# A change to a kernel

A Trainium2 kernel in Tile. Each change is traced through the code before it is run; then its result is given, and at the end why.

## The inputs

From the reference program:

~~~python
D_MODEL = 1024
BATCH = 1
SEQ = 512
DEPTH = 2
EPS = 1e-6
GLA_HEADS = 4
GLA_DV = D_MODEL // (2 * GLA_HEADS)
GLA_DK = GLA_DV // 2
GLA_RANK = 16
GLA_GATE_NORM = 16.0
GLA_CHUNK = 64
DSA_HEADS = 4
DSA_DH = D_MODEL // (2 * DSA_HEADS)
IDX_HEADS = 8
IDX_DIM = 64
TOPK_MAX = 256
Q_BLOCK = 128
RET_HEADS = 4
RET_DK = D_MODEL // RET_HEADS
RET_DV = 2 * RET_DK
RET_CHUNK = 64
ROPE_BASE = 10000.0
D_FF = ((8 * D_MODEL + 3 * 256 - 1) // (3 * 256)) * 256
EVEN_SPLITS = (GLA_HEADS * GLA_DK,
               GLA_HEADS * GLA_DK,
               GLA_HEADS * GLA_DV,
               GLA_RANK,
               GLA_HEADS * GLA_DV,
               DSA_HEADS * DSA_DH,
               DSA_DH,
               DSA_DH,
               IDX_HEADS * IDX_DIM,
               IDX_DIM,
               IDX_HEADS)
EVEN_IN = sum(EVEN_SPLITS)
EVEN_MIX = GLA_HEADS * GLA_DV + DSA_HEADS * DSA_DH
ODD_IN = sum(ODD_SPLITS)
ODD_MIX = RET_HEADS * RET_DV
def setup_inputs(seed: int = 0) -> dict:
    key = jax.random.key(seed)
    ks = jax.random.split(key, 20)
    ne = (DEPTH + 1) // 2
    no = DEPTH // 2
    f32 = jnp.float32
    def dense(k, shape, fan_in):
        return jax.random.normal(k, shape, f32) * (fan_in ** -0.5)
    def gain(k, shape):
        return 1.0 + 0.02 * jax.random.normal(k, shape, f32)
    return {
        "x": jax.random.normal(ks[0], (BATCH, SEQ, D_MODEL), f32),
        "even_attn_norm": gain(ks[1], (ne, D_MODEL)),
        "even_w_in": dense(ks[2], (ne, D_MODEL, EVEN_IN), D_MODEL),
        "even_gla_wa2": dense(ks[3], (ne, GLA_RANK, GLA_HEADS * GLA_DK), GLA_RANK),
        "even_gla_ba2": 0.1 * jax.random.normal(ks[4], (ne, GLA_HEADS * GLA_DK), f32),
        "even_gla_norm": gain(ks[5], (ne, GLA_DV)),
        "even_w_out": dense(ks[6], (ne, EVEN_MIX, D_MODEL), EVEN_MIX),
        "odd_attn_norm": gain(ks[7], (no, D_MODEL)),
        "odd_w_in": dense(ks[8], (no, D_MODEL, ODD_IN), D_MODEL),
        "odd_ret_norm": gain(ks[9], (no, RET_DV)),
        "odd_w_out": dense(ks[10], (no, ODD_MIX, D_MODEL), ODD_MIX),
        "ffn_norm": gain(ks[11], (DEPTH, D_MODEL)),
        "ffn_w_gate": dense(ks[12], (DEPTH, D_MODEL, D_FF), D_MODEL),
        "ffn_w_up": dense(ks[13], (DEPTH, D_MODEL, D_FF), D_MODEL),
        "ffn_w_down": dense(ks[14], (DEPTH, D_FF, D_MODEL), D_FF),
        "final_norm": gain(ks[15], (D_MODEL,)),
    }
def setup_inputs(seed=0):
    import zlib
    import numpy as np
    out = dict(_drawn_inputs(seed))
    spreads = {}
    factors = {'even_gla_norm': 4.155,
     'odd_attn_norm': 2.999,
     'odd_ret_norm': 6.169,
     'ffn_norm': 2.68,
     'final_norm': 2.864}
    for name, (base, spread) in spreads.items():
        noise = np.random.default_rng([zlib.crc32(name.encode()), seed]).standard_normal(out[name].shape)
        drawn = base * np.exp(spread * noise) if base else spread * noise
        out[name] = __import__('jax').numpy.asarray(drawn.astype(out[name].dtype))
    for name, factor in factors.items():
        out[name] = (out[name] * factor).astype(out[name].dtype)
    return out
~~~

## The kernel

This version passes the check below.

~~~python
from contextlib import ExitStack
import numpy as np
import concourse.bass as bass
import concourse.tile as tile
from concourse import mybir
from concourse._compat import with_exitstack
F32 = mybir.dt.float32
F32R = mybir.dt.float32r
U8 = mybir.dt.uint8
AF = mybir.ActivationFunctionType
ALU = mybir.AluOpType
AX = mybir.AxisListType
P = 128
T = 512
D = 1024
KT = D // P
NT = T // P
EPS = 1e-6
GH, GDK, GDV, CH = 4, 64, 128, 64
NCH = T // CH
IH, IDIM = 8, 64
TOPK = 128
DH = 128
RH, RDK, RDV = 4, 256, 512
DFF = 2816
NF = DFF // P
FBLK = ((0, 6), (6, 12), (12, 18), (18, 22))
NQ = (NF - 2) // 2
NDOWN = (0, 0, 3, 3, 2, 3, 3, 2, 3, 3)
NEG = -3.0e38
MARK = -3.3e38
WB = 4
ALL = slice(0, T)
HALF = (slice(0, T // 2), slice(T // 2, T))
NHALF = 3
SIDE = (2, 2, 4, 4, 3, 3, 3, 3, 3, 3, 3, 3)
SM_EVEN, SM_ODD, SM_F0, SM_F1, SM_FIN, SM_GLA, SM_RET, SM_BA2, SM_N = 0, 8, 16, 24, 32, 40, 41, 45, 47
@with_exitstack
def trunk(ctx: ExitStack, tc: tile.TileContext, a, out):
    nc = tc.nc
    PS = bass.MemoryType.PSUM
    kp = ctx.enter_context(tc.tile_pool(name="kp", bufs=1))
    sp = ctx.enter_context(tc.tile_pool(name="sp", bufs=8))
    cp = ctx.enter_context(tc.tile_pool(name="cp", bufs=1))
    wp = ctx.enter_context(tc.tile_pool(name="wp", bufs=3))
    tp = ctx.enter_context(tc.tile_pool(name="tp", bufs=8))
    accp = ctx.enter_context(tc.tile_pool(name="accp", bufs=4, space=PS))
    auxp = ctx.enter_context(tc.tile_pool(name="auxp", bufs=4, space=PS))
    def acc():
        return accp.tile([P, 512], F32, tag="acc", name="acc")
    def aux():
        return auxp.tile([P, 512], F32, tag="aux", name="aux")
    def tt_(name, dt=F32, n=512):
        return tp.tile([P, n], dt, tag="t", name=name)
    def st(name, n=8):
        return sp.tile([P, n], F32, tag="s", name=name)
    sched = [a["we"][j] for j in range(23)] + [a["weo"][j] for j in range(8)]
    def block_of(i):
        return next(b for b, (b0, b1) in enumerate(FBLK) if b0 <= 2 * i + 2 < b1)
    def ffn_events():
        ev = [("P1", 0), ("P2", 0)]
        todo = []
        for i in range(NQ):
            first = i > 0 and block_of(i) != block_of(i - 1)
            if first:
                todo += [("D", block_of(i) - 1, n) for n in range(KT)]
            after = ("P5", "P2", "P3") if first else ("P7", "P1", "P2")
            n = NDOWN[i]
            for name, j in (("P7", i), ("P6", i), ("P1", i + 1), ("P5", i), ("P2", i + 1), ("P3", i), ("Q4", i)):
                if j < NQ:
                    ev.append((name, j))
                if name in after and n:
                    ev.append(todo.pop(0))
                    n -= 1
        return ev + todo
    EVENTS = ffn_events()
    def ffn_sched(l):
        for f in range(2):
            sched.append(a["wgu"][l, f, 0])
            sched.append(a["wgu"][l, f, 1])
        quads = [{} for _ in range(NQ)]
        def load(q, nm, src, own):
            q[nm] = state["fp"].tile([P, 1024], F32, tag="q", name="q", bufs=5) if own else wtile()
            nc.sync.dma_start(q[nm], src)
        def first(name, i):
            q, w = quads[i], a["wq"][l, i]
            if name == "P1":
                load(q, "a11", w[0, 0], True)
            elif name == "P2":
                load(q, "a12", w[0, 1], True)
            elif name == "P7":
                load(q, "a21", w[1, 0], False)
                q["s3"] = wtile()
                nc.vector.tensor_add(q["s3"], q["a11"], q["a21"])
            elif name == "P6":
                load(q, "a22", w[1, 1], True)
                nc.vector.tensor_add(q["a21"], q["a21"], q["a22"])
                nc.vector.tensor_add(q["a11"], q["a21"], q["a11"])
            elif name == "P3":
                nc.vector.tensor_add(q["a12"], q["a12"], q["a11"])
        part = {"P1": "a11", "P2": "a12", "P7": "s3", "P6": "a11", "P5": "a21", "P3": "a12", "Q4": "a22"}
        for e in EVENTS:
            if e[0] == "D":
                b0, b1 = FBLK[e[1]]
                sched.append(a["wd"][l, e[2], :, b0 * P:b1 * P])
            else:
                sched.append((lambda e=e: first(*e), lambda e=e: quads[e[1]][part[e[0]]]))
        b0, b1 = FBLK[-1]
        for n in range(KT):
            sched.append(a["wd"][l, n, :, b0 * P:b1 * P])
    ffn_sched(0)
    for h in range(RH):
        sched += [a["wo"][h, j] for j in range(4)]
        if h:
            sched += [a["woo"][h - 1, j] for j in range(4)]
        sched += [a["wo"][h, j] for j in range(4, 12)]
    sched += [a["woo"][RH - 1, j] for j in range(4)]
    ffn_sched(1)
    ready = []
    state = {"i": 0, "a": 0, "lo": "v"}
    AHEAD = 2
    def wtile():
        return wp.tile([P, 1024], F32, tag="w", name="w", bufs=WB)
    def parts(shift=0):
        return tuple(wp.tile([P, 1088], F32R, tag=nm, name=nm)[:, shift:shift + 1024] for nm in ("wh", "wl"))
    def wtiles():
        return (wtile(),) + parts()
    def lo_sub(o, x, h):
        (nc.vector if state["lo"] == "v" else nc.gpsimd).tensor_sub(o, x, h.bitcast(F32))
    def prepare():
        if state["i"] >= len(sched):
            return
        i = state["i"]
        state["i"] += 1
        state["a"] = max(state["a"], i)
        while state["a"] < min(i + 2, len(sched)):
            if isinstance(sched[state["a"]], tuple):
                sched[state["a"]][0]()
            state["a"] += 1
        if isinstance(sched[i], tuple):
            w, n = sched[i][1](), 1024
            wh, wl = parts(16)
        else:
            n = sched[i].shape[-1]
            w, wh, wl = wtiles()
            nc.sync.dma_start(w[:, :n], sched[i])
        nc.scalar.activation(wh[:, :n], w[:, :n], AF.Copy)
        lo_sub(wl[:, :n], w[:, :n], wh[:, :n])
        ready.append((wh, wl))
    def slab():
        while len(ready) <= AHEAD and state["i"] < len(sched):
            prepare()
        return ready.pop(0)
    def mm3(ps, ops, start=True, stop=True, skip=False):
        n = len(ops)
        for i, (lh, ll, rh, rl) in enumerate(ops):
            nc.tensor.matmul(ps, lh, rh, start=start and i == 0, stop=False, skip_group_check=skip)
            nc.tensor.matmul(ps, lh, rl, start=False, stop=False, skip_group_check=skip)
            nc.tensor.matmul(ps, ll, rh, start=False, stop=stop and i == n - 1, skip_group_check=skip)
    def split(h, l, src):
        nc.scalar.activation(h, src, AF.Copy)
        nc.vector.tensor_sub(l, src, h.bitcast(F32))
    onest = tt_("onest", n=P)
    nc.gpsimd.memset(onest, 1.0)
    onesr = kp.tile([P, P], F32R, name="onesr")
    nc.scalar.activation(onesr, onest, AF.Copy)
    onesm = onesr.bitcast(F32)
    ones = onesm[:, 0:1]
    epst = kp.tile([P, 1], F32, name="epst")
    nc.gpsimd.memset(epst, EPS)
    scr = kp.tile([P, 1], F32, name="scr")
    nc.scalar.activation(scr, ones, AF.Abs_reciprocal_sqrt)
    sm = kp.tile([P, SM_N], F32, name="sm")
    X = [cp.tile([P, T], F32, name=f"x{k}") for k in range(KT)]
    XH = [None] * KT
    XL = [None] * KT
    W0 = [wtiles(), wtiles()]
    state["i"] = 2
    nc.sync.dma_start(sm, a["sm"])
    for k in range(KT):
        nc.sync.dma_start(X[k], a["xT"][k])
        if k % 2 == 0:
            s = slice(k * P, (k + 2) * P)
            for i in range(2):
                nc.sync.dma_start(W0[i][0][:, s], sched[i][:, s])
    ident = kp.tile([P, P], F32, name="ident")
    nc.sync.dma_start(ident, a["ident"])
    def prep(k, g0):
        XH[k] = cp.tile([P, T], F32R, tag=f"xh{k}", name="xh")
        XL[k] = cp.tile([P, T], F32R, tag=f"xl{k}", name="xl")
        g = sm[:, g0 + k:g0 + k + 1]
        nc.scalar.activation(XH[k], X[k], AF.Copy, scale=g)
        nc.vector.scalar_tensor_tensor(XL[k], X[k], g, XH[k].bitcast(F32), op0=ALU.mult, op1=ALU.subtract)
    def addsq(k, accsq):
        if k == 0:
            nc.scalar.activation(accsq, X[k], AF.Square)
        else:
            sq = tt_("sq")
            nc.scalar.activation(sq, X[k], AF.Square)
            nc.gpsimd.tensor_add(accsq, accsq, sq)
    def new_accsq():
        return cp.tile([P, T], F32, tag="accsq", name="accsq")
    def inv_sqrt(out, sums, dim, c, y):
        nc.scalar.activation(y, sums, AF.Abs_reciprocal_sqrt, scale=1.0 / dim, bias=epst)
        nc.vector.scalar_tensor_tensor(c, sums, EPS * dim, y, op0=ALU.add, op1=ALU.mult)
        nc.vector.scalar_tensor_tensor(c, c, -0.5 / dim, y, op0=ALU.mult, op1=ALU.mult)
        nc.vector.scalar_tensor_tensor(out, c, 1.5, y, op0=ALU.add, op1=ALU.mult)
    def rstd(sqs, dim):
        n = len(sqs) * NT
        ps = aux()
        for i, group in enumerate(sqs):
            for t in range(NT):
                for j, s in enumerate(group):
                    nc.tensor.matmul(ps[:, i * NT + t:i * NT + t + 1], s[:, t * P:(t + 1) * P], ones,
                                     start=j == 0, stop=j == len(group) - 1)
        v, y, o = (st(nm)[:, :n] for nm in ("v", "y", "o"))
        inv_sqrt(o, ps[:, :n], dim, v, y)
        return o
    def bcast(rt, i):
        ps = aux()
        for t in range(NT):
            nc.tensor.transpose(ps[:, t * P:(t + 1) * P],
                                rt[:, i * NT + t:i * NT + t + 1].to_broadcast([P, P]), ident)
        return ps
    def norm_b(sq, dim, out):
        ps = aux()
        h, l = tt_("nh", F32R), tt_("nl", F32R)
        split(h, l, sq)
        nc.tensor.matmul(ps, onesr, h, start=True, stop=False)
        nc.tensor.matmul(ps, onesr, l, start=False, stop=True)
        c, y = tt_("c"), tt_("y")
        inv_sqrt(out, ps, dim, c, y)
        return out
    def new_rb():
        return cp.tile([P, T], F32, tag="rb", name="rb")
    def layer_rstd(group):
        rt = rstd([group], D)
        ps = bcast(rt, 0)
        rb = new_rb()
        nc.scalar.activation(rb, ps, AF.Copy)
        return rt, rb
    def proj_b():
        wh, wl = slab()
        ps = acc()
        mm3(ps, [(wh[:, k * P:(k + 1) * P], wl[:, k * P:(k + 1) * P], XH[k], XL[k]) for k in range(KT)])
        return ps
    def proj_a():
        pv = [acc() for _ in range(NT)]
        for j in range(4):
            wh, wl = slab()
            for t in range(NT):
                ts_ = slice(t * P, (t + 1) * P)
                mm3(pv[t], [(XH[2 * j + kk][:, ts_], XL[2 * j + kk][:, ts_], wh[:, kk * 512:kk * 512 + 512],
                             wl[:, kk * 512:kk * 512 + 512]) for kk in range(2)], start=j == 0, stop=j == 3)
        return pv
    def out_proj(ys, final=None, between=None, late=False):
        def ops(w, n, ks):
            cols = [slice((n % 2 * 4 + k) * P, (n % 2 * 4 + k + 1) * P) for k in range(4)]
            return [(w[0][:, cols[k]], w[1][:, cols[k]], ys[k][0], ys[k][1]) for k in ks]
        early = []
        if late:
            for n2 in range(2):
                w = slab()
                for n in (2 * n2, 2 * n2 + 1):
                    ps = acc()
                    mm3(ps, ops(w, n, range(3)), stop=False)
                    early.append((w, ps))
        for n in range(KT):
            if n < len(early):
                w, ps = early[n]
                mm3(ps, ops(w, n, [3]), start=False)
            else:
                if n % 2 == 0:
                    w = slab()
                ps = acc()
                mm3(ps, ops(w, n, range(4)))
            nc.vector.tensor_add(X[n], X[n], ps)
            if final is not None:
                final(n)
            if between is not None:
                between(n)
    ps_misc, ps_iq0 = acc(), acc()
    for k in range(KT):
        prep(k, SM_EVEN)
        if k % 2 == 0:
            s = slice(k * P, (k + 2) * P)
            for w, wh, wl in W0:
                nc.scalar.activation(wh[:, s], w[:, s], AF.Copy)
                nc.vector.tensor_sub(wl[:, s], w[:, s], wh[:, s].bitcast(F32))
        for ps, (w, wh, wl) in zip((ps_misc, ps_iq0), W0):
            mm3(ps, [(wh[:, k * P:(k + 1) * P], wl[:, k * P:(k + 1) * P], XH[k], XL[k])], start=k == 0, stop=k == KT - 1)
    accsq = new_accsq()
    for k in range(KT):
        addsq(k, accsq)
    ev = ExitStack()
    ep = ev.enter_context(tc.tile_pool(name="ep", bufs=1))
    def et(name, tag, dt=F32, n=512):
        return ep.tile([P, n], dt, tag=tag, name=name)
    def et4(name, tag, dt=F32):
        return ep.tile([P, 4, 512], dt, tag=tag, name=name)
    IQ = [ps_iq0, proj_b()]
    rt, rb = layer_rstd([accsq])
    cneg = ep.tile([P, T], F32, name="cneg")
    nc.gpsimd.memset(cneg[:, :T - P], 0.0)
    nc.sync.dma_start(cneg[:, T - P:], a["cneg"])
    gmask = kp.tile([P, P], U8, name="gmask")
    gmf = tt_("gmf", n=P)
    nc.sync.dma_start(gmf, a["gmask"])
    nc.vector.tensor_copy(gmask, gmf)
    wa2 = et("wa2", "sc1", n=GH * GDK)
    nc.sync.dma_start(wa2[64:80], a["wa2"])
    smask = et("smask", "dvl")
    nc.gpsimd.memset(smask, 1.0)
    nc.gpsimd.memset(smask[:, ::CH], 0.0)
    misc = et("misc", "dvh")
    nc.vector.tensor_mul(misc, ps_misc, rb)
    ikh, ikl = et("ikh", "dkh", F32R), et("ikl", "dkl", F32R)
    for hf in (slice(0, 64), slice(64, 128)):
        nc.scalar.activation(ikh[hf], misc[0:64], AF.Copy)
    for hf in (slice(0, 64), slice(64, 128)):
        nc.vector.tensor_sub(ikl[hf], misc[0:64], ikh[0:64].bitcast(F32))
    ps = aux()
    for t in range(NT):
        nc.tensor.transpose(ps[:, t * IH:(t + 1) * IH], misc[96:96 + IH, t * P:(t + 1) * P],
                            ident[96:96 + IH, 96:96 + IH])
    iw = kp.tile([P, NT * IH], F32, name="iw")
    nc.vector.tensor_scalar(iw, ps[:, :NT * IH], IH ** -0.5, None, op0=ALU.mult)
    iqs = [et4("iqa", "big0", F32R), et4("iqb", "big1", F32R)]
    lo_, hi_ = slice(0, 64), slice(64, 128)
    def iq_evac(i, ps):
        q = tt_("iq")
        nc.vector.tensor_mul(q, ps, rb)
        A, B = iqs[0][:, i, :], iqs[1][:, i, :]
        nc.scalar.activation(A[lo_], q[lo_], AF.Copy)
        nc.scalar.activation(B[hi_], q[hi_], AF.Copy)
        nc.vector.tensor_sub(A[hi_], q[lo_], A[lo_].bitcast(F32))
        nc.vector.tensor_sub(B[lo_], q[hi_], B[hi_].bitcast(F32))
    iq_evac(0, IQ[0])
    iq_evac(1, IQ[1])
    for i in range(2, 4):
        iq_evac(i, proj_b())
    WK = {}
    SELN = {0: cneg[:, T - P:]}
    def scores(i, heads):
        n = (i + 1) * P
        if i not in WK:
            WK[i] = et("sc", f"sc{i}", n=n)
        sc = WK[i]
        for h in heads:
            q = iqs[h % 2][:, h // 2, i * P:(i + 1) * P]
            ps = aux()
            nc.tensor.matmul(ps[:, :n], q, ikh[:, :n], start=True, stop=False)
            nc.tensor.matmul(ps[:, :n], q, ikl[:, :n], start=False, stop=True)
            r = tt_("relu")
            nc.scalar.activation(r[:, :n], ps[:, :n], AF.Relu, scale=IDIM ** -0.5)
            nc.vector.scalar_tensor_tensor(sc, r[:, :n], iw[:, i * IH + h:i * IH + h + 1],
                                           cneg[:, T - n:] if h == 0 else sc, op0=ALU.mult, op1=ALU.add)
    def topk():
        for i in (3, 2, 1):
            sc = WK[i]
            for r in range(TOPK // 8):
                m = sp.tile([P, 8], F32, tag="m8", name="m8", bufs=2)
                nc.vector.max(m, sc)
                nc.vector.match_replace(sc, m, sc, MARK)
                yield
            nc.vector.tensor_scalar(sc, sc, -3.2e38, NEG, op0=ALU.is_gt, op1=ALU.mult)
            SELN[i] = sc
            yield
    tk = topk()
    def rounds(n):
        for _ in range(n):
            next(tk, None)
    state["lo"] = "p"
    scores(3, range(0, 4))
    ck = et4("ck", "ck")
    cum, KTL = [ck[:, 0, :], ck[:, 1, :]], [ck[:, 2, :], ck[:, 3, :]]
    DEC = []
    AZ, MN = [], []
    for p in range(2):
        pz = aux()
        nc.tensor.matmul(pz, wa2[64:80, p * P:(p + 1) * P], misc[64:80], start=True, stop=True)
        b = sm[:, SM_BA2 + p:SM_BA2 + p + 1]
        az, mn = tt_("az"), tt_("mn")
        nc.scalar.activation(az, pz, AF.Abs, bias=b)
        nc.vector.tensor_scalar(mn, pz, b, 0.0, op0=ALU.add, op1=ALU.min)
        AZ.append(az)
        MN.append(mn)
    for az in AZ:
        nc.scalar.activation(az, az, AF.Exp, scale=-1.0)
    for az in AZ:
        nc.scalar.activation(az, az, AF.Ln, bias=1.0)
    for p in range(2):
        nc.gpsimd.tensor_sub(MN[p], MN[p], AZ[p])
        nc.vector.tensor_tensor_scan(cum[p], smask, MN[p], 0.0, op0=ALU.mult, op1=ALU.add)
    scores(3, range(4, 8))
    qz = et4("qz", "qz")
    for h in range(GH):
        nc.gpsimd.memset(qz[hi_ if h % 2 == 0 else lo_, h, :], 0.0)
    for p in range(2):
        ps = proj_b()
        eq = tt_("eq")
        nc.scalar.activation(eq, cum[p], AF.Exp, scale=1.0 / 16)
        q = tt_("q")
        nc.vector.tensor_mul(q, ps, rb)
        for hh, s in enumerate((lo_, hi_)):
            nc.vector.scalar_tensor_tensor(qz[s, 2 * p + hh, :], q[s], GDK ** -0.5, eq[s], op0=ALU.mult, op1=ALU.mult)
        rounds(2)
    kzt = ep.tile([P, 2, NT, 2, P], F32, tag="kz", name="kz")
    kz = [kzt[:, 0], kzt[:, 1]]
    nc.gpsimd.memset(kz[0][hi_], 0.0)
    nc.gpsimd.memset(kz[1][lo_], 0.0)
    KE = []
    for p in range(2):
        ps = proj_b()
        k = tt_("k")
        nc.vector.tensor_mul(k, ps, rb)
        ek = tt_("ek")
        nc.scalar.activation(ek, cum[p], AF.Exp, scale=-1.0 / 16)
        nc.gpsimd.tensor_mul(KTL[p], k, ek)
        dl = tt_("dl")
        cv = cum[p].rearrange("p (c j) -> p c j", j=CH)
        nc.gpsimd.tensor_sub(dl.rearrange("p (c j) -> p c j", j=CH),
                             cv[:, :, CH - 1:CH].to_broadcast([P, NCH, CH]), cv)
        nc.scalar.activation(dl, dl, AF.Exp, scale=1.0 / 16)
        ke = tt_("ke")
        nc.gpsimd.tensor_mul(ke, k, dl)
        KE.append(ke)
        dec = kp.tile([P, NCH], F32, name=f"dec{p}")
        nc.scalar.activation(dec, cv[:, :, CH - 1], AF.Exp, scale=1.0 / 16)
        DEC.append(dec)
        rounds(2)
        scores(2, range(4 * p, 4 * p + 4))
    gv = et4("gv", "gv")
    pv = proj_a()
    for t in range(NT):
        nc.scalar.activation(gv[:, t, :], pv[t], AF.Copy, scale=rt[:, t:t + 1])
        rounds(1)
    for p in range(2):
        ps = aux()
        for t in range(NT):
            nc.tensor.transpose(ps[:, t * P:(t + 1) * P], KE[p][:, t * P:(t + 1) * P], ident)
        pk = ps.rearrange("p (t d) -> p t d", d=P)
        nc.scalar.activation(kz[0][lo_, :, p, :], pk[lo_], AF.Copy)
        nc.scalar.activation(kz[1][hi_, :, p, :], pk[hi_], AF.Copy)
    scores(1, range(0, 8))
    rounds(2)
    at = et4("at", "at")
    nc.gpsimd.memset(at, 0.0)
    for t in range(NT):
        ps = aux()
        for h in range(GH):
            nc.tensor.matmul(ps[:, h * P:(h + 1) * P], KTL[h // 2][:, t * P:(t + 1) * P],
                             qz[:, h, t * P:(t + 1) * P], start=True, stop=True)
        nc.vector.copy_predicated(at[:, t, :].rearrange("p (h i) -> p h i", i=P),
                                  gmask[:, None, :].to_broadcast([P, GH, P]),
                                  ps.rearrange("p (h i) -> p h i", i=P))
        rounds(1)
    S = ep.tile([P, NCH, 2, P], F32, tag="S", name="S")
    def state_step(c):
        ps = aux()
        for p in range(2):
            nc.tensor.matmul(ps[:, p * 256:(p + 1) * 256], kz[c % 2][:, c // 2, p, :],
                             gv[:, c // 2, p * 256:(p + 1) * 256], start=True, stop=True)
        for p in range(2):
            for hh, s in enumerate((lo_, hi_)):
                kv = ps[s, p * 256 + hh * P:p * 256 + hh * P + P]
                if c == 0:
                    nc.vector.tensor_copy(S[s, 1, p, :], kv)
                else:
                    nc.vector.scalar_tensor_tensor(S[s, c + 1, p, :], S[s, c, p, :], DEC[p][s, c:c + 1], kv,
                                                   op0=ALU.mult, op1=ALU.add)
    dqh, dql = et4("dqh", "dqh", F32R), et4("dql", "dql", F32R)
    dkh, dkl = et("dkh", "dkh", F32R), et("dkl", "dkl", F32R)
    def dq_evac(oh, ol, ps):
        q = tt_("dq")
        nc.vector.tensor_mul(q, ps, rb)
        split(oh, ol, q)
    for h in range(2):
        ps = proj_b()
        for c in range(4 * h, min(4 * h + 4, NCH - 1)):
            state_step(c)
        dq_evac(dqh[:, h, :], dql[:, h, :], ps)
        rounds(3)
    OG = et4("og", "ck")
    NORMS = []
    def gla_out(p, u):
        po = aux().rearrange("p (h t) -> p h t", h=2)
        first = True
        for t in (2 * u, 2 * u + 1):
            for hh in range(2):
                h = 2 * p + hh
                c = (t - 2 * u) * P
                nc.tensor.matmul(po[:, hh, c:c + P], gv[:, t, h * P:(h + 1) * P], at[:, t, h * P:(h + 1) * P],
                                 start=first, stop=False, skip_group_check=True)
                first = False
        for c in range(max(1, 4 * u), 4 * u + 4):
            nc.tensor.matmul(po[:, :, (c - 4 * u) * CH:(c - 4 * u + 1) * CH], S[:, c, p, :],
                             qz[:, 2 * p:2 * p + 2, c * CH:(c + 1) * CH], start=False, stop=c == 4 * u + 3,
                             skip_group_check=True)
        y = OG[:, 2 * p:2 * p + 2, u * 256:(u + 1) * 256]
        nc.scalar.activation(y, po, AF.Copy)
        sq = tt_("sqg")
        sv = sq.rearrange("p (h t) -> p h t", h=2)
        nc.scalar.activation(sv, po, AF.Square)
        NORMS.append((y, sq, sv))
    def gla_norms(n):
        for _ in range(n):
            y, sq, sv = NORMS.pop(0)
            norm_b(sq, GDV, sq)
            nc.vector.scalar_tensor_tensor(y, y, sm[:, SM_GLA:SM_GLA + 1], sv, op0=ALU.mult, op1=ALU.mult)
    for h in range(2, 4):
        ps = proj_b()
        gla_out(0, h - 2)
        gla_out(1, h - 2)
        dq_evac(dqh[:, h, :], dql[:, h, :], ps)
        rounds(3)
    ps = proj_b()
    gla_norms(2)
    dq_evac(dkh, dkl, ps)
    rounds(3)
    ps = proj_b()
    gla_norms(2)
    dvT = tt_("dvT")
    nc.vector.tensor_mul(dvT, ps, rb)
    rounds(2)
    ps = aux()
    for t in range(NT):
        nc.tensor.transpose(ps[:, t * P:(t + 1) * P], dvT[:, t * P:(t + 1) * P], ident)
    dvh, dvl = et("dvh", "dvh", F32R), et("dvl", "dvl", F32R)
    split(dvh, dvl, ps)
    PN = {}
    def attn(i):
        n = (i + 1) * P
        qs = slice(i * P, (i + 1) * P)
        pt = {3: "S", 2: "gv", 1: "at", 0: "qz"}[i]
        pn = et4("pn", pt)
        PN[i] = pn
        for h in range(4):
            ps = aux()
            mm3(ps[:, :n], [(dqh[:, h, qs], dql[:, h, qs], dkh[:, :n], dkl[:, :n])])
            s = pn[:, h, :n]
            nc.vector.scalar_tensor_tensor(s, ps[:, :n], DH ** -0.5, SELN[i][:, :n], op0=ALU.mult, op1=ALU.add)
            mx = st("mx")
            nc.vector.tensor_reduce(mx[:, 0:1], s, axis=AX.X, op=ALU.max, negate=True)
            nc.scalar.activation(s, s, AF.Exp, bias=mx[:, 0:1], accum_out=mx[:, 1:2])
            nc.vector.reciprocal(mx[:, 2:3], mx[:, 1:2])
            nc.vector.tensor_scalar(s, s, mx[:, 2:3], None, op0=ALU.mult)
            yield
    def attn_out(i):
        po = aux()
        pt = []
        def product(j):
            js = slice(j * P, (j + 1) * P)
            mm3(po, [(dvh[:, js], dvl[:, js], pt[j][0], pt[j][1])], start=j == 0, stop=j == i)
        for j in range(i + 1):
            js = slice(j * P, (j + 1) * P)
            ps = aux()
            for h in range(4):
                nc.tensor.transpose(ps[:, h * P:(h + 1) * P], PN[i][:, h, js], ident)
            ph, pl = tt_("pth", F32R), tt_("ptl", F32R)
            split(ph, pl, ps)
            pt.append((ph, pl))
            if j:
                product(j - 1)
            yield
        product(i)
        pq = po.rearrange("p (h q) -> p h q", q=P)
        qs = slice(i * P, (i + 1) * P)
        nc.scalar.activation(yd[0][:, :, qs], pq, AF.Copy)
        nc.vector.tensor_sub(yd[1][:, :, qs], pq, yd[0][:, :, qs].bitcast(F32))
        yield
    def chain(*gens):
        for g in gens:
            yield from g
    def steps(g, n):
        for _ in range(n):
            next(g, None)
    state["lo"] = "v"
    sg = ep.tile([P, 4, 512], F32, tag="kz", name="sg")
    yd = [et4("ydh", "big0", F32R), et4("ydl", "big1", F32R)]
    side = chain(attn(0), attn(3), attn_out(0), attn_out(3), attn(2), attn_out(2), attn(1), attn_out(1))
    YG = []
    rounds(17)
    for h in range(GH):
        ps = proj_b()
        g = tt_("g")
        nc.vector.tensor_mul(g, ps, rb)
        nc.scalar.activation(sg[:, h, :], g, AF.Silu)
        y = OG[:, h, :]
        nc.gpsimd.tensor_mul(y, y, sg[:, h, :])
        steps(side, SIDE[h])
        rounds(5)
    for h in range(GH):
        yh = cp.tile([P, T], F32R, tag=f"xh{h + 4}", name="yh")
        yl = cp.tile([P, T], F32R, tag=f"xl{h + 4}", name="yl")
        split(yh, yl, OG[:, h, :])
        YG.append((yh, yl))
    rounds(100)
    out_proj(YG, between=lambda n: steps(side, SIDE[4 + n]))
    steps(side, 100)
    state["lo"] = "v"
    def mk_final(g0, box):
        box["acc"] = new_accsq()
        def f(n, c=None):
            prep(n, g0)
            addsq(n, box["acc"])
        return f
    box = {}
    out_proj([(yd[0][:, h, :], yd[1][:, h, :]) for h in range(4)], mk_final(SM_F0, box))
    ev.close()
    H = T // 2
    def ffn(box, g0, final, halves=False):
        fp = state["fp"]
        AH = {}
        CH_ = [fp.tile([P, T], F32R, tag=f"ch{k}", name="ch") for k in range(4)]
        CL_ = [fp.tile([P, T], F32R, tag=f"cl{k}", name="cl") for k in range(4)]
        DH_ = [fp.tile([P, T], F32R, tag=f"dh{k}", name="dh") for k in range(2)]
        DL_ = [fp.tile([P, T], F32R, tag=f"dl{k}", name="dl") for k in range(2)]
        lo, hi = HALF
        def gain(k):
            return sm[:, g0 + k:g0 + k + 1]
        def mixed(k):
            x12, tn, td = tt_("x12"), tt_("tn"), tt_("td")
            nc.scalar.activation(x12[:, lo], X[k][:, hi], AF.Copy, scale=gain(k))
            nc.vector.scalar_tensor_tensor(tn[:, lo], X[k + 4][:, hi], gain(k + 4), x12[:, lo],
                                           op0=ALU.mult, op1=ALU.subtract)
            nc.scalar.activation(CH_[k][:, lo], tn[:, lo], AF.Copy)
            nc.vector.scalar_tensor_tensor(tn[:, hi], X[k][:, lo], gain(k), tn[:, lo], op0=ALU.mult, op1=ALU.add)
            nc.scalar.activation(CH_[k][:, hi], tn[:, hi], AF.Copy, scale=-1.0)
            nc.vector.scalar_tensor_tensor(td[:, lo], X[k + 4][:, lo], gain(k + 4), tn[:, hi],
                                           op0=ALU.mult, op1=ALU.subtract)
            d = HALF[k % 2]
            nc.scalar.activation(DH_[k // 2][:, d], td[:, lo], AF.Copy, scale=-1.0)
            nc.vector.tensor_sub(CL_[k][:, lo], tn[:, lo], CH_[k][:, lo].bitcast(F32))
            nc.vector.scalar_tensor_tensor(CL_[k][:, hi], tn[:, hi], -1.0, CH_[k][:, hi].bitcast(F32),
                                           op0=ALU.mult, op1=ALU.subtract)
            nc.vector.scalar_tensor_tensor(DL_[k // 2][:, d], td[:, lo], -1.0, DH_[k // 2][:, d].bitcast(F32),
                                           op0=ALU.mult, op1=ALU.subtract)
        def n1():
            ds = []
            for k in range(4):
                d = tt_("n1")
                nc.vector.tensor_sub(d[:, lo], X[k][:, lo], X[k][:, hi])
                nc.scalar.activation(XH[k][:, hi], d[:, lo], AF.Copy, scale=gain(k))
                ds.append(d)
            for k in range(4):
                nc.vector.scalar_tensor_tensor(XL[k][:, hi], ds[k][:, lo], gain(k), XH[k][:, hi].bitcast(F32),
                                               op0=ALU.mult, op1=ALU.subtract)
        forms = {
            "P1": [(XH[k][:, lo], XL[k][:, lo]) for k in range(4)],
            "P2": [(XH[k + 4][:, lo], XL[k + 4][:, lo]) for k in range(4)],
            "P3": [(XH[k + 4][:, hi], XL[k + 4][:, hi]) for k in range(4)],
            "P5": [(XH[k][:, hi], XL[k][:, hi]) for k in range(4)],
            "P7": [(CH_[k][:, lo], CL_[k][:, lo]) for k in range(4)],
            "P6": [(CH_[k][:, hi], CL_[k][:, hi]) for k in range(4)],
            "Q4": [(DH_[k // 2][:, HALF[k % 2]], DL_[k // 2][:, HALF[k % 2]]) for k in range(4)],
        }
        def product(ps, w, name, start):
            for gu in range(2):
                cols = [slice(gu * 512 + k * P, gu * 512 + (k + 1) * P) for k in range(4)]
                mm3(ps[:, HALF[gu]], [(w[0][:, cols[k]], w[1][:, cols[k]]) + forms[name][k] for k in range(4)],
                    start=start and gu == 0, skip=True)
        def act(f, g, u, neg):
            nc.scalar.activation(g, g, AF.Silu, scale=-1.0 if neg else 1.0)
            yield
            nc.vector.tensor_mul(u, u, g)
            ah = fp.tile([P, T], F32R, tag="a", name="ah", bufs=20)
            al = fp.tile([P, T], F32R, tag="a", name="al", bufs=20)
            nc.scalar.activation(ah, u, AF.Copy, scale=-1.0 if neg else 1.0)
            yield
            if neg:
                nc.vector.scalar_tensor_tensor(al, u, -1.0, ah.bitcast(F32), op0=ALU.mult, op1=ALU.subtract)
            else:
                nc.vector.tensor_sub(al, u, ah.bitcast(F32))
            AH[f] = (ah, al)
        rb = None
        for f in range(2):
            pg = proj_b()
            if rb is None:
                rb = norm_b(box["acc"], D, new_rb())
            mixed(2 * f)
            pu = proj_b()
            g, u = tt_("g"), tt_("u")
            nc.vector.tensor_mul(g, pg, rb)
            nc.vector.tensor_mul(u, pu, rb)
            for _ in act(f, g, u, False):
                pass
            mixed(2 * f + 1)
        Q = [{} for _ in range(NQ)]
        pend = []
        def rbh(c):
            return rb[:, None, c].to_broadcast([P, 2, H])
        def gu_tile():
            return fp.tile([P, 2, T], F32, tag="gu", name="gu", bufs=3)
        def pair(ps):
            return ps.rearrange("p (g t) -> p g t", g=2)
        def after(name, i):
            q = Q[i]
            if name in ("P1", "P6"):
                q[name] = tt_("c")
                nc.scalar.activation(q[name], q["z"], AF.Copy)
            elif name == "P2":
                q["gu1"] = gu_tile()
                c = q["gu1"][:, :, lo]
                nc.vector.tensor_add(c, pair(q["P1"]), pair(q["y"]))
                nc.vector.tensor_mul(c, c, rbh(lo))
            elif name == "P5":
                u4 = tt_("c")
                nc.scalar.activation(u4, q["z"], AF.Copy)
                q["gu2"] = gu_tile()
                nc.vector.tensor_add(q["gu2"][:, :, hi], pair(u4), pair(q["v"]))
            elif name == "P3":
                nc.vector.tensor_mul(q["gu1"][:, :, hi], pair(q["z"]), rbh(hi))
                yield from act(2 * i + 2, q["gu1"][:, 0, :], q["gu1"][:, 1, :], False)
            elif name == "Q4":
                gu = q["gu2"]
                nc.vector.tensor_add(gu[:, :, lo], pair(q["P6"]), pair(q["v"]))
                nc.vector.tensor_mul(gu, gu, rb[:, None, :].to_broadcast([P, 2, T]))
                yield from act(2 * i + 3, gu[:, 0, :], gu[:, 1, :], True)
            yield
        def down(n, w, c, bi, ps):
            wh, wl = w
            b0, b1 = FBLK[bi]
            mm3(ps[:, c], [(wh[:, k * P:(k + 1) * P], wl[:, k * P:(k + 1) * P], AH[b0 + k][0][:, c], AH[b0 + k][1][:, c])
                           for k in range(b1 - b0)])
        def add(n, ps):
            nc.vector.tensor_add(X[n], X[n], ps)
            yield
        def follow():
            for g in list(pend):
                if next(g, 1) == 1:
                    pend.remove(g)
        for e in EVENTS:
            w = slab()
            follow()
            if e[0] == "D":
                ps = aux()
                down(e[2], w, ALL, e[1], ps)
                pend.append(add(e[2], ps))
                continue
            name, i = e
            q = Q[i]
            if name == "P1":
                q["z"] = acc()
            elif name == "P7":
                q["v"] = acc()
            elif name == "P2":
                q["y"] = aux()
            bank = {"P1": "z", "P6": "z", "P5": "z", "P3": "z", "P7": "v", "Q4": "v", "P2": "y"}[name]
            product(q[bank], w, name, name in ("P1", "P7", "P2"))
            pend.append(after(name, i))
            if e == ("P1", 0):
                n1()
        while pend:
            follow()
        whole = KT - NHALF if halves else KT
        def last(n, w, c):
            ps = acc()
            down(n, w, c, len(FBLK) - 1, ps)
            nc.vector.tensor_add(X[n][:, c], X[n][:, c], ps[:, c])
            final(n, c)
        for n in range(whole):
            last(n, slab(), ALL)
        ws = [slab() for n in range(whole, KT)]
        for c in HALF:
            for n in range(whole, KT):
                last(n, ws[n - whole], c)
    box2 = {}
    with tc.tile_pool(name="fp0", bufs=1) as state["fp"]:
        ffn(box, SM_F0, mk_final(SM_ODD, box2))
    od = ExitStack()
    op = od.enter_context(tc.tile_pool(name="op", bufs=1))
    def ot(name, tag, bufs, dt=F32):
        return op.tile([P, T], dt, tag=tag, name=name, bufs=bufs)
    cosr = sinr = None
    box = {}
    SG = None
    for h in range(RH):
        QK = []
        for w in range(2):
            p1 = proj_b()
            if cosr is None:
                rt, rb = layer_rstd([box2["acc"]])
                cosr, sinr = (op.tile([P, T], F32, name=nm) for nm in ("cosr", "sinr"))
                nc.sync.dma_start(cosr, a["cos"])
                nc.sync.dma_start(sinr, a["sin"])
                nc.vector.tensor_mul(cosr, cosr, rb)
                nc.vector.tensor_mul(sinr, sinr, rb)
            p2 = proj_b()
            t1, t2, t3, t4 = (tt_(f"r{z}") for z in range(4))
            nc.vector.tensor_mul(t1, p1, cosr)
            nc.vector.tensor_mul(t4, p1, sinr)
            nc.vector.tensor_mul(t2, p2, sinr)
            nc.vector.tensor_mul(t3, p2, cosr)
            nc.gpsimd.tensor_sub(t1, t1, t2)
            nc.gpsimd.tensor_add(t3, t3, t4)
            for z in (t1, t3):
                zh, zl = ot("zh", "z", 8, F32R), ot("zl", "z", 8, F32R)
                split(zh, zl, z)
                QK.append((zh, zl))
        if SG is not None:
            out_proj(SG)
        rm = ot("rm", "rm", 2)
        nc.sync.dma_start(rm, a["rmask"][h])
        V = []
        for t, ps in enumerate(proj_a()):
            vh, vl = ot("vh", "v", 8, F32R), ot("vl", "v", 8, F32R)
            nc.scalar.activation(vh, ps, AF.Copy, scale=rt[:, t:t + 1])
            nc.vector.scalar_tensor_tensor(vl, ps, rt[:, t:t + 1], vh.bitcast(F32), op0=ALU.mult, op1=ALU.subtract)
            V.append((vh, vl))
        AT = []
        for j in range(NT):
            n = T - j * P
            js = slice(j * P, (j + 1) * P)
            ps = aux()
            mm3(ps[:, :n], [(QK[2 + d][0][:, js], QK[2 + d][1][:, js], QK[d][0][:, j * P:], QK[d][1][:, j * P:])
                            for d in range(2)])
            s = tt_("s")
            nc.vector.tensor_mul(s[:, :n], ps[:, :n], rm[:, :n])
            ah, al = ot("ath", "at", 8, F32R), ot("atl", "at", 8, F32R)
            split(ah[:, :n], al[:, :n], s[:, :n])
            AT.append((ah, al))
        GS = []
        def gate():
            ps = proj_b()
            g = ot("gs", "gs", 4)
            nc.vector.tensor_mul(g, ps, rb)
            nc.scalar.activation(g, g, AF.Silu)
            GS.append(g)
        gate()
        O = []
        asq = None
        for v in range(4):
            po = aux()
            vs = slice(v * P, (v + 1) * P)
            for j in range(NT):
                n = T - j * P
                mm3(po[:, j * P:], [(V[j][0][:, vs], V[j][1][:, vs], AT[j][0][:, :n], AT[j][1][:, :n])],
                    start=j == 0, stop=j == NT - 1, skip=True)
            o = ot("o", "o", 4)
            nc.scalar.activation(o, po, AF.Copy)
            O.append(o)
            if v == 0:
                asq = ot("asq", "asq", 1)
                nc.scalar.activation(asq, po, AF.Square)
            else:
                sq = tt_("sq")
                nc.scalar.activation(sq, po, AF.Square)
                nc.gpsimd.tensor_add(asq, asq, sq)
        gate()
        rhb = norm_b(asq, RDV, asq)
        SG = []
        for v in range(4):
            if v >= 2:
                gate()
            y = O[v]
            nc.vector.scalar_tensor_tensor(y, y, sm[:, SM_RET + v:SM_RET + v + 1], rhb, op0=ALU.mult, op1=ALU.mult)
            nc.vector.tensor_mul(y, y, GS[v])
            yh, yl = ot("yh", "y", 8, F32R), ot("yl", "y", 8, F32R)
            split(yh, yl, y)
            SG.append((yh, yl))
    out_proj(SG, mk_final(SM_F1, box), late=True)
    od.close()
    asq = new_accsq()
    NG = 3
    xg = [cp.tile([P, T], F32, tag=f"xh{n}", name="xg") for n in range(NG)]
    outs = out.rearrange("n p t -> p n t")
    queues = (nc.sync, nc.scalar)
    late = {}
    fin = []
    def scale(c, rb):
        n = 0
        for q in range(4):
            o = cp.tile([P, 2, T // 2], F32, tag=f"xl{q}", name="fin")
            for j in range(2):
                if q == 0:
                    nc.gpsimd.tensor_mul(o[:, j, :], xg[n][:, c], rb)
                else:
                    nc.vector.scalar_tensor_tensor(o[:, j, :], X[n][:, c], sm[:, SM_FIN + n:SM_FIN + n + 1], rb,
                                                   op0=ALU.mult, op1=ALU.mult)
                n += 1
            queues[q % 2].dma_start(outs[:, n - 2:n, c], o)
    def finish(c):
        m = T // 2
        ps = aux()[:, :m]
        nc.tensor.matmul(ps, onesm, asq[:, c], start=True, stop=False)
        for n in range(KT - NHALF, KT):
            nc.tensor.matmul(ps, onesm, late[n][:, c], start=False, stop=n == KT - 1)
        for args in fin:
            scale(*args)
        rb, v, y = (tt_(nm)[:, :m] for nm in ("rb", "v", "y"))
        inv_sqrt(rb, ps, D, v, y)
        fin.append((c, rb))
        if len(fin) == 2:
            scale(c, rb)
    def final(n, c):
        if n == 0:
            nc.scalar.activation(asq[:, c], X[n][:, c], AF.Square)
        else:
            sq = late.get(n)
            if sq is None:
                sq = tt_("sq")
                if n >= KT - NHALF:
                    late[n] = sq
            nc.scalar.activation(sq[:, c], X[n][:, c], AF.Square)
            if n < KT - NHALF:
                nc.gpsimd.tensor_add(asq[:, c], asq[:, c], sq[:, c])
        if n < NG:
            nc.scalar.activation(xg[n], X[n], AF.Copy, scale=sm[:, SM_FIN + n:SM_FIN + n + 1])
        if n == 1:
            nc.scalar.activation(scr, ones, AF.Abs_reciprocal_sqrt)
        if n == KT - 1:
            finish(c)
    with tc.tile_pool(name="fp1", bufs=1) as state["fp"]:
        ffn(box, SM_F1, final, halves=True)
def _slabs(w):
    k, n = w.shape
    return w.reshape(k // P, P, n // P, P).transpose(2, 1, 0, 3).reshape(n // P, P, k)
def _slabs_a(w):
    return w.reshape(4, 2, P, 512).transpose(0, 2, 1, 3).reshape(4, P, 1024)
def _slabs_out(w):
    return w.reshape(4, P, 4, 2, P).transpose(2, 1, 3, 0, 4).reshape(4, P, 1024)
def _arrays(i):
    f = np.float32
    g = {k: np.asarray(v) for k, v in i.items()}
    W = g["even_w_in"][0]
    o = np.cumsum([0, 256, 256, 512, 16, 512, 512, 128, 128, 512, 64, 8])
    gq, gk, gv, ga, gr, dq, dk, dv, iq, ik, iw = (W[:, o[j]:o[j + 1]] for j in range(11))
    misc = np.zeros((D, P), f)
    misc[:, 0:64], misc[:, 64:80], misc[:, 96:104] = ik, ga, iw
    arr = {}
    arr["we"] = np.concatenate([_slabs(misc), _slabs(iq), _slabs(gq), _slabs(gk), _slabs_a(gv),
                                _slabs(dq), _slabs(dk), _slabs(dv), _slabs(gr)])
    wo = g["even_w_out"][0]
    arr["weo"] = np.concatenate([_slabs_out(wo[:512]), _slabs_out(wo[512:])])
    W = g["odd_w_in"][0]
    q, k, v, r = W[:, :1024], W[:, 1024:2048], W[:, 2048:4096], W[:, 4096:]
    arr["wo"] = np.stack([np.concatenate([
        _slabs(q[:, h * 256:(h + 1) * 256]), _slabs(k[:, h * 256:(h + 1) * 256]),
        _slabs_a(v[:, h * 512:(h + 1) * 512]), _slabs(r[:, h * 512:(h + 1) * 512])]) for h in range(RH)])
    wo = g["odd_w_out"][0]
    arr["woo"] = np.stack([_slabs_out(wo[h * 512:(h + 1) * 512]) for h in range(RH)])
    wgu = np.stack([np.stack([_slabs(g["ffn_w_gate"][l]), _slabs(g["ffn_w_up"][l])], 1) for l in range(2)])
    arr["wgu"] = wgu[:, :2]
    arr["wq"] = wgu[:, 2:].reshape(2, NQ, 2, 2, P, 2, 512).transpose(0, 1, 2, 5, 4, 3, 6).reshape(2, NQ, 2, 2, P, 1024)
    arr["wd"] = np.stack([_slabs(g["ffn_w_down"][l]) for l in range(2)])
    arr["xT"] = g["x"][0].T.reshape(KT, P, T)
    arr["wa2"] = g["even_gla_wa2"][0]
    col = lambda v: v.reshape(-1, P).T
    arr["sm"] = np.concatenate([col(g["even_attn_norm"][0]), col(g["odd_attn_norm"][0]), col(g["ffn_norm"][0]),
                                col(g["ffn_norm"][1]), col(g["final_norm"]), col(g["even_gla_norm"][0]),
                                col(g["odd_ret_norm"][0]), col(g["even_gla_ba2"][0])], 1)
    arr["ident"] = np.eye(P, dtype=f)
    s = np.arange(P)
    arr["cneg"] = np.where(s[None, :] <= s[:, None], 0.0, NEG).astype(f)
    arr["gmask"] = ((s[None, :] >= s[:, None]) & (s[None, :] // CH == s[:, None] // CH)).astype(f)
    half = RDK // 2
    inv = f(10000.0) ** (-np.arange(half, dtype=f) / f(half))
    ang = (np.arange(T, dtype=f)[None, :] * inv.astype(f)[:, None]).astype(f)
    arr["cos"], arr["sin"] = np.cos(ang).astype(f), np.sin(ang).astype(f)
    lg = np.log1p(-np.exp2(-5.0 - np.arange(RH)))
    rel = np.arange(T)[None, :] - s[:, None]
    arr["rmask"] = np.stack([np.where(rel >= 0, np.exp(lg[h] * np.maximum(rel, 0)), 0.0) * RDK ** -0.5
                             for h in range(RH)]).astype(f)
    return {k: np.ascontiguousarray(v) for k, v in arr.items()}
def kernel(**inputs):
    import concourse.bacc as bacc
    from concourse.bass_utils import run_bass_kernel_spmd as run
    arrays = _arrays(inputs)
    nc = bacc.Bacc("TRN2", target_bir_lowering=False, num_devices=1)
    aps = {k: nc.dram_tensor(f"in_{k}", v.shape, mybir.dt.from_np(v.dtype), kind="ExternalInput").ap()
           for k, v in arrays.items()}
    out = nc.dram_tensor("out_0", (KT, P, T), F32, kind="ExternalOutput").ap()
    with tile.TileContext(nc) as tc:
        trunk(tc, aps, out)
    r = run(nc, [{f"in_{k}": v for k, v in arrays.items()}], core_ids=[0])
    y = r.results[0]["out_0"]
    return np.ascontiguousarray(np.asarray(y).reshape(D, T).T)[None]
~~~

## The check

Each version is built for the chip and then run in the instruction-level simulator with its race detector on. The run must end, and the outputs must be finite and agree with the reference within bounds. A version can fail by a data race, a semaphore race, a deadlock, NaN or inf, wrong values, a read of memory that it has not written, or a refusal by the build. The simulator fills memory that was never written with NaN and refuses most reads of bytes that still belong to an earlier tile. Tile gives a tile its slot at its first write; tiles of one tag take their slots in the order in which the code first writes them, while other ready work may be reordered; a deadlock over slots is found when the kernel is built.

## Change 1, to the kernel above

~~~diff
--- before.py
+++ after.py
@@ -125,8 +125,6 @@
         return tuple(wp.tile([P, 1088], F32R, tag=nm, name=nm)[:, shift:shift + 1024] for nm in ("wh", "wl"))
     def wtiles():
         return (wtile(),) + parts()
-    def lo_sub(o, x, h):
-        (nc.vector if state["lo"] == "v" else nc.gpsimd).tensor_sub(o, x, h.bitcast(F32))
     def prepare():
         if state["i"] >= len(sched):
             return
@@ -143,9 +141,15 @@
         else:
             n = sched[i].shape[-1]
             w, wh, wl = wtiles()
-            nc.sync.dma_start(w[:, :n], sched[i])
+            d = F32 if state["lo"] == "v" else F32R
+            nc.sync.dma_start(w[:, :n].bitcast(d), sched[i].bitcast(d))
         nc.scalar.activation(wh[:, :n], w[:, :n], AF.Copy)
-        lo_sub(wl[:, :n], w[:, :n], wh[:, :n])
+        if state["lo"] == "v":
+            nc.vector.tensor_sub(wl[:, :n], w[:, :n], wh[:, :n].bitcast(F32))
+        else:
+            nc.scalar.activation(wl[:, :n], w[:, :n], AF.Copy, scale=-1.0)
+            nc.gpsimd.dma_start(w[:, :n].bitcast(F32R), wl[:, :n], accum_op=ALU.add)
+            wl = w.bitcast(F32R)
         ready.append((wh, wl))
     def slab():
         while len(ready) <= AHEAD and state["i"] < len(sched):
@@ -370,7 +374,7 @@
     def rounds(n):
         for _ in range(n):
             next(tk, None)
-    state["lo"] = "p"
+    state["lo"] = "d"
     scores(3, range(0, 4))
     ck = et4("ck", "ck")
     cum, KTL = [ck[:, 0, :], ck[:, 1, :]], [ck[:, 2, :], ck[:, 3, :]]
~~~

### Trace

1. The diff, hunk by hunk.
 - Hunk 1 deletes `lo_sub`, which chose Vector or GpSimd for `wl = w - wh`. Its only caller is in `prepare()`.
 - Hunk 2, load line: with `state["lo"] == "v"`, `d = F32`, otherwise `d = F32R`. Both the SBUF slice `w[:, :n]` (tag "w", 4 slots, [128,1024]) and the DRAM slab `sched[i]` are bitcast to `d` on the SP queue.
 - Hunk 2, low part: in "v" it is the Vector subtraction as before. Otherwise ScalarE writes `-w` into `wl`, a GpSimd DMA accumulates `wl` into `w` viewed as F32R, and the name `wl` is rebound to `w.bitcast(F32R)`.
 - Hunk 3 renames the mode from "p" to "d" in the even layer. No shape or pool changes.

2. Removed name. `lo_sub(wl[:, :n], w[:, :n], wh[:, :n])` was the only use, and it is replaced in both arms. The `state` dictionary starts with `"lo": "v"`. The later assignments are "d" and then "v" twice, so no stray "p" remains. Closed by `if state["lo"] == "v":`.

3. Which slabs take the "d" arm? `state["i"] = 2` after the two W0 slabs. The first `slab()` (in `IQ = [ps_iq0, proj_b()]`) prepares 2, 3, 4 and pops 2. The two `iq_evac(i, proj_b())` trips prepare 5 and pop 3, then prepare 6 and pop 4. At `state["lo"] = "d"`, `ready` holds 5 and 6.
 The next `slab()` comes from `for p in range(2): ps = proj_b()` with the gq weights: `len(ready)` is 2, so `prepare()` runs for i = 7 in mode "d" and slab 5 is popped.
 Until `state["lo"] = "v"` the pops are gq 2, gk 2, gv 4, dq 4, dk 1, dv 1, which is 14 pops: 5 to 18. The prepared slabs are 7 to 20. All are entries of `we`, with last dim 1024, and none is a tuple. So the `else` branch with `sched[i].bitcast(d)`, `d = F32R`, is traced fourteen times on every build. Middle trip i = 13 and last trip i = 20 have the same shapes.

4. Is the "d" load legal on its queue? The line is `nc.sync.dma_start(w[:, :n].bitcast(d), sched[i].bitcast(d))`. The issuer is SP, so the descriptors are hardware generated. The destination dtype is float32r, and so is the source by bitcast, so the two look equal on paper.
 The Trainium skill's page "DMA: Bandwidth & Descriptors" says that a cast during a DMA belongs to the software path issued from GpSimd, and that a float32r source is read as float32, so a DMA with a float32r destination counts as a cast whatever its source. It adds that this restriction is enforced at build time.
 By that rule the bitcast on the source does not make the types match: the source counts as float32 and the destination is float32r. The instruction is a casting DMA on SP. Bitcasting both sides is therefore not harmless, and the first such instruction is the one for slab i = 7.

5. Does the passing code already issue such a load? In the original, `nc.sync.dma_start(w[:, :n], sched[i])` has F32 on both sides. The W0 loads, `X[k]`, `rm`, `cosr` and `load(q, nm, src, own)` all write F32 tiles too. Every F32R tile there is written by ScalarE or Vector. Nothing in the earlier version shows an SP DMA to float32r being accepted. The question stays with step 4.

6. Is the accumulating DMA legal? `nc.gpsimd.dma_start(w[:, :n].bitcast(F32R), wl[:, :n], accum_op=ALU.add)` is issued from GpSimd, where the same page allows both accumulate and cast. Both ends are SBUF, and 128 partitions by 1024 elements name each element once. The queue restriction does not touch it. Whether a cast and an accumulate may be combined in one such DMA, the Trainium skill does not say.

7. Is it ordered? The accumulate reads and later writes `w`. Earlier accesses are the SP load, the ScalarE read for `wh`, and the ScalarE read for `-w`. Later accesses are the matmuls through `w.bitcast(F32R)`. The skill warns that nothing holds the bytes of an accumulate against other accesses. Here the accesses all go through tile `w` or a view of it, and Tile derives semaphores from tile accesses. The load is waited for by the ScalarE reads, and those reads precede the accumulate as a write-after-read. The `wl` source tile is written by ScalarE before the DMA reads it. No unordered pair is seen.

8. Slots. `w` now lives until its matmuls instead of until the subtraction. At most three entries sit in `ready` just before the pop, and the consumer of the previous pop may still be running. With 4 slots, the load of slab i, for i = 11 to 20, waits for the matmuls of slab i-4. When i = 11 is prepared, slabs 9 and 10 are ready, 8 has been popped and traced, and 7's matmuls were traced earlier. So the wait is only on earlier instructions.
 `wh` has 3 slots: a slab i prepared in mode "d" waits for slab i-3, which was popped and fully traced before `prepare(i)`. That lifetime is unchanged, and the `wl` parts free sooner. No cycle arises. The FFN quads take `wtile()` only after mode "v" returns, so the W tag there keeps its old lifetimes.

9. Arithmetic. `wh = round(w)` and `wl = round(-w) = -wh` by symmetry, so `w + wl = w - wh` would be the intended residual. However, if the load itself converts to float32r, `w` is already rounded and the residual is zero. The q, k, v and attention projections would then lose their low weight part. Whether that exceeds the bounds cannot be settled from the lines, and it is reached only if the build takes the load.

10. SBUF growth: none, since the pools and tags are the same. `wl = w.bitcast(F32R)` is 1024 wide and matches the slices `k * P:(k + 1) * P` up to 1024, and `kk * 512:kk * 512 + 512` up to 1024. No out-of-bounds access.

11. Weighing. The one certain fault is the SP DMA with a float32r destination from step 4. Step 3 shows that it is traced at slab 7 on every build, before any execution. The possible precision loss of step 9 comes after it. Ordering and slots close. The forecast is that the build refuses the kernel at the casting DMA issued on the SP queue.

Verdict before the run: the build refuses it (chance of passing: 9 in 100).

### Result

The version was refused by the build.

~~~text
ValueError: only gpsimd can initiate dmas that cast (dtypes that differ, or float32r to float32r), but attempted to cast in_=AP(tensor=DRamTensorHandle(name='in_we', shape=VecI64([23, 128, 1024]), dtype=dt.float32r, base_partition=0, manual_sbuf_range=None, manual_base_name=None, donated_from=None), offset=917504, ap=[[1024, 128], [1, 1024]], const_val=None, runtime_checks=(), dep_tracking_offset=None) to out=AP(tensor=Tile(name='w_494', shape=VecI64([128, 1024]), dtype=dt.float32r, base_partition=0, manual_sbuf_range=None, manual_base_name=None, donated_from=None), offset=0, ap=[[1024, 128], [1, 1024]], const_val=None, runtime_checks=(), dep_tracking_offset=None)
  line 404, in trunk: ps = proj_b()
  line 247, in proj_b: wh, wl = slab()
  line 156, in slab: prepare()
  line 145, in prepare: nc.sync.dma_start(w[:, :n].bitcast(d), sched[i].bitcast(d))
~~~

## Trying a fix

Step 4 found it. Offset 917504 is 7 * 128 * 1024, slab 7 of `in_we`, the first in mode "d"; its SP load casts to float32r tile `w_494`. A repair needs a plain F32 load, while accumulating `w` into `wl` keeps every writer of the matmul operand float32r.

~~~diff
--- before.py
+++ after.py
@@ -142,6 +142,5 @@
             n = sched[i].shape[-1]
             w, wh, wl = wtiles()
-            d = F32 if state["lo"] == "v" else F32R
-            nc.sync.dma_start(w[:, :n].bitcast(d), sched[i].bitcast(d))
+            nc.sync.dma_start(w[:, :n], sched[i])
         nc.scalar.activation(wh[:, :n], w[:, :n], AF.Copy)
         if state["lo"] == "v":
@@ -149,6 +148,5 @@
         else:
             nc.scalar.activation(wl[:, :n], w[:, :n], AF.Copy, scale=-1.0)
-            nc.gpsimd.dma_start(w[:, :n].bitcast(F32R), wl[:, :n], accum_op=ALU.add)
-            wl = w.bitcast(F32R)
+            nc.gpsimd.dma_start(wl[:, :n], w[:, :n].bitcast(F32R), accum_op=ALU.add)
         ready.append((wh, wl))
     def slab():
~~~

The SP load is F32 on both sides again. `wl` starts as `-wh` and the GpSimd DMA adds the unrounded `w`, which gives `w - wh`. Tile orders the load, both ScalarE reads, the DMA and the matmuls, and both tags keep their original lifetimes. The remaining risk is the float32r accumulate itself: the build may refuse it, or a rounding of its source would leave a zero residual. No SBUF is added, so passing is somewhat likelier than not. Chance of passing: 66 in 100.

The patched version passed the check.

The run confirms the refusal is cured: the SP load no longer casts, and GpSimd's float32r accumulate builds and meets the bounds. Passing does not show that the low part is nonzero, since no run measured it, and the patched version was not run on a chip. No order is added. The patch gives up accumulating in place in `w` but keeps the DMA-made low part. The printed code shows no other casting load on SP.

## Why change 1 failed

The Trainium skill's page "DMA: Bandwidth & Descriptors" ties casting to DMAs issued from GpSimd and counts every float32r destination as a cast, so bitcasting the source as well does not avoid it. Before the change, `nc.sync.dma_start(w[:, :n], sched[i])` was F32 on both sides, and float32r was written only by compute engines; `lo_sub` on GpSimd wrote the low part in mode "p".

On a chip. The build refuses this version, so no program exists and nothing reaches a chip.

The trace in hindsight. The forecast was right. Step 4 decided it, with step 3's count of the slabs.

Step 3 is false in "traced fourteen times on every build": the build stops at the first of those loads.

Step 5 is false in "Every F32R tile there is written by ScalarE or Vector": in mode "p", `lo_sub` wrote `wl` with `nc.gpsimd`.

Step 9 is false in "The q, k, v and attention projections": the gq slabs 5 and 6 were prepared in "v"; the affected slabs 7 to 20 are gk, gv, dq, dk, dv and the first two of gr.

Step 9's possible loss at the load was never run; the patched version loads F32. Its passing run settles step 6's open doubt for a DMA from GpSimd with float32r on both sides, with `wl` as the destination: cast plus accumulate builds there. The original direction, into `w`, was not run.

To carry over. When a DMA's destination is float32r, by a bitcast or by the tile's own dtype, check the issuing engine: a float32r destination counts as a cast even from a float32r source, and only GpSimd may issue it.
